# Input projection prologue: a separate buffer for the first block's scaled rows, an earlier load of the second block, and the load semaphores rebalanced

A Trainium2 kernel in raw Bass, reviewed for correctness before it was run.

## The reference

~~~python
import jax, jax.numpy as jnp
from jax import lax
import numpy as np
D_MODEL = 1024
BATCH = 1
SEQ = 2048
DEPTH = 1
DEC_BATCH = 1
DEC_SEQ = 1024
PAST_LEN = 128
MIX_WIDTH = D_MODEL
A_HEADS = 4
A_HEAD_DIM = MIX_WIDTH // 8
A_WIDTH = A_HEADS * A_HEAD_DIM
B_GROUPS = 4
B_GROUP_DIM = MIX_WIDTH // 8
B_WIDTH = B_GROUPS * B_GROUP_DIM
POOL_WINDOWS = (2, 4, 8, 16)
D_FF = ((8 * D_MODEL // 3 + 255) // 256) * 256
EPS = 1e-6
kernel_name = 'hybrid_fourier_pool_encoder'
def rmsnorm(x, g):
    xf = x.astype(jnp.float32)
    r = lax.rsqrt(jnp.mean(xf * xf, axis=-1, keepdims=True) + EPS)
    return (xf * r * g.astype(jnp.float32)).astype(x.dtype)
def fourier_mix(za, w_a):
    f = jnp.fft.fftn(za.astype(jnp.float32), axes=(1, 3), norm='ortho').real
    f = f.astype(za.dtype)
    return jnp.einsum('bshc,hcd->bshd', f, w_a)
def centred_mean(u, k):
    s = u.shape[1]
    cs = jnp.concatenate([jnp.zeros_like(u[:, :1]), jnp.cumsum(u, axis=1)], axis=1)
    t = jnp.arange(s)
    lo = jnp.clip(t - k // 2, 0, s)
    hi = jnp.clip(t + k // 2, 0, s)
    sums = jnp.take(cs, hi, axis=1) - jnp.take(cs, lo, axis=1)
    cnt = (hi - lo).astype(jnp.float32)
    return sums / cnt[None, :, None]
def pool_mix(zb, w_b, scale_b):
    zf = zb.astype(jnp.float32)
    pooled = jnp.stack([centred_mean(zf[:, :, g], POOL_WINDOWS[g]) for g in range(B_GROUPS)], axis=2)
    d = (pooled - zf).astype(zb.dtype)
    y = jnp.einsum('bsgc,gcd->bsgd', d, w_b)
    return y * scale_b.reshape(B_GROUPS, B_GROUP_DIM)
def encoder_layer(x, norm1_g, w_in, w_fourier, w_pool, pool_scale, w_out, norm2_g, w_gate, w_up, w_down):
    b, s, _ = x.shape
    h = rmsnorm(x, norm1_g)
    z = h @ w_in
    za = z[..., :A_WIDTH].reshape(b, s, A_HEADS, A_HEAD_DIM)
    zb = z[..., A_WIDTH:].reshape(b, s, B_GROUPS, B_GROUP_DIM)
    ya = fourier_mix(za, w_fourier).reshape(b, s, A_WIDTH)
    yb = pool_mix(zb, w_pool, pool_scale).reshape(b, s, B_WIDTH)
    x = x + jnp.concatenate([ya, yb], axis=-1) @ w_out
    h = rmsnorm(x, norm2_g)
    x = x + (jax.nn.silu(h @ w_gate) * (h @ w_up)) @ w_down
    return x
def trunk(x, norm1_g, w_in, w_fourier, w_pool, pool_scale, w_out, norm2_g, w_gate, w_up, w_down, normf_g):
    for l in range(DEPTH):
        x = encoder_layer(x, norm1_g[l], w_in[l], w_fourier[l], w_pool[l], pool_scale[l], w_out[l],
                          norm2_g[l], w_gate[l], w_up[l], w_down[l])
    return rmsnorm(x, normf_g)
def setup_inputs(seed: int = 0) -> dict:
    key = jax.random.key(seed)
    ks = jax.random.split(key, 16)
    f32 = jnp.float32
    def nrm(k, shape, fan_in):
        return jax.random.normal(k, shape, f32) * (fan_in ** -0.5)
    return {
        'x_prompt': jax.random.normal(ks[0], (BATCH, SEQ, D_MODEL), f32),
        'x_sample': jax.random.normal(ks[1], (DEC_BATCH, DEC_SEQ, D_MODEL), f32),
        'norm1_g': 1.0 + 0.02 * jax.random.normal(ks[2], (DEPTH, D_MODEL), f32),
        'w_in': nrm(ks[3], (DEPTH, D_MODEL, MIX_WIDTH), D_MODEL),
        'w_fourier': nrm(ks[4], (DEPTH, A_HEADS, A_HEAD_DIM, A_HEAD_DIM), A_HEAD_DIM),
        'w_pool': nrm(ks[5], (DEPTH, B_GROUPS, B_GROUP_DIM, B_GROUP_DIM), B_GROUP_DIM),
        'pool_scale': 1.0 + 0.02 * jax.random.normal(ks[6], (DEPTH, B_WIDTH), f32),
        'w_out': nrm(ks[7], (DEPTH, MIX_WIDTH, D_MODEL), MIX_WIDTH),
        'norm2_g': 1.0 + 0.02 * jax.random.normal(ks[8], (DEPTH, D_MODEL), f32),
        'w_gate': nrm(ks[9], (DEPTH, D_MODEL, D_FF), D_MODEL),
        'w_up': nrm(ks[10], (DEPTH, D_MODEL, D_FF), D_MODEL),
        'w_down': nrm(ks[11], (DEPTH, D_FF, D_MODEL), D_FF),
        'normf_g': 1.0 + 0.02 * jax.random.normal(ks[12], (D_MODEL,), f32),
    }
def reference(x_prompt, x_sample, norm1_g, w_in, w_fourier, w_pool, pool_scale, w_out, norm2_g, w_gate, w_up, w_down, normf_g):
    y_prompt = trunk(x_prompt, norm1_g, w_in, w_fourier, w_pool, pool_scale, w_out, norm2_g, w_gate, w_up, w_down, normf_g)
    y_sample = trunk(x_sample, norm1_g, w_in, w_fourier, w_pool, pool_scale, w_out, norm2_g, w_gate, w_up, w_down, normf_g)
    return (y_prompt, y_sample)
_drawn_inputs = setup_inputs
def setup_inputs(seed=0):
    import zlib
    import numpy as np
    out = dict(_drawn_inputs(seed))
    spreads = {}
    factors = {'norm1_g': 4.09, 'pool_scale': 5.19, 'norm2_g': 13.121, 'normf_g': 8.335}
    for name, (base, spread) in spreads.items():
        noise = np.random.default_rng([zlib.crc32(name.encode()), seed]).standard_normal(out[name].shape)
        drawn = base * np.exp(spread * noise) if base else spread * noise
        out[name] = __import__('jax').numpy.asarray(drawn.astype(out[name].dtype))
    for name, factor in factors.items():
        out[name] = (out[name] * factor).astype(out[name].dtype)
    return out
~~~

## The kernel before

This version passed the check below.

Parts that the change does not touch are left out, as marked.

~~~python
import math
from collections import namedtuple
from contextlib import ExitStack
import numpy as np
import concourse.bass as bass
from concourse import mybir
F32 = mybir.dt.float32
F32R = mybir.dt.float32r
ALU = mybir.AluOpType
ACT = mybir.ActivationFunctionType
P = 128
D = 1024
KT = D // P
SEQS = (2048, 1024)
TOKENS = sum(SEQS)
HALF = 512
EPS = 1e-6
HEADS = 4
WINDOWS = (2, 4, 8, 16)
PAD = max(WINDOWS) // 2
BASE = 256
D_FF = 2816
FT = D_FF // P
SCRATCH = (SEQS[0] // 2 + SEQS[0] // 4) + (SEQS[0] // 2 + 1)
DMA = 16
ROW = 4 * P
BLOCK = 2 * HALF
NB = TOKENS // BLOCK
A_ORDER = (0, 3, 4, 1, 5, 6, 2)
# ... lines 30 to 34 left out
SQUARE = 32
ROWS = P // SQUARE
# ... lines 37 to 71 left out
def edge_counts():
# ... lines 73 to 76 left out
    return np.tile(np.array(out, np.float32), (P, 1))
class Ahead:
    def __init__(self, nc, ctx):
        self.nc = nc
        self.bottom = -(-nc.sbuf_base // ROW) * ROW
        TW = table_places()[1]
        tables = self.bottom + 4 * (2 + HEADS) * P
        above = tables + 4 * TW
        self.tables_bytes = above - self.bottom
        def sb(name, shape, dt, offset):
            return nc.alloc_sbuf_tensor_at(name, shape, dt, offset=offset)
        def sem(name):
            return ctx.enter_context(nc.semaphore(name))
        K = 1024
        self.chan_loaded = sem("chan_loaded")
        self.tab_lo = sb("tab_lo", [P, TW], F32R, tables)
        self.tab_raw = sb("tab_raw", [P, TW], F32, tables)
        self.y_raw = [sb(f"y_raw{i}", [P, KT, 2 * P], F32, tables + 8 * K * i) for i in range(2)]
        self.zy = sb("zy", [P, HEADS * SEQS[0]], F32, above)
        self.xin = [sb("xin0", [P, 4, D], F32, above), sb("xin1", [P, 4, D], F32, tables)]
        self.chan = sb("chan", [P, 2, P], F32, above + 8 * K)
        self.wf = sb("wf", [P, HEADS, P], F32, above + 9 * K)
        at = above + 16 * K
        self.h_hi = [sb("h_hi0", [P, KT, HALF], F32R, at + 32 * K), sb("h_hi1", [P, KT, HALF], F32R, at)]
        self.h_lo = [sb("h_lo0", [P, KT, HALF], F32R, at + 48 * K), sb("h_lo1", [P, KT, HALF], F32R, at + 16 * K)]
        at += 32 * K
        self.tab_hi = sb("tab_hi", [P, TW], F32R, at)
        self.scratch_at = at + 4 * TW
        self.junk = sb("junk1", [P, D], mybir.dt.bfloat16, at + 32 * K)
        at = self.scratch_at + 4 * SCRATCH
        at = -(-at // ROW) * ROW
        self.w_place = at
        self.chan_w_at = (self.bottom + K, at + 18 * K + 2 * K + 768)
        at += 64 * K
        self.z_out = sb("z_out", [P, 2, HALF], F32, at)
        self.still = sb("still", [P, HALF], F32R, at)
        at += 4 * K
        self.folds_at = at
        at += 8 * K
        WIDE = HALF + PAD
        self.zb = sb("zb", [P, 4, PAD + WIDE + PAD], F32, at)
        at += 16 * (PAD + WIDE + PAD)
        self.zk = sb("zk", [P, 3, WIDE], F32, at)
        at += 12 * WIDE
        self.win = [sb(f"win{i}", [P, PAD + WIDE + PAD], F32, at + i * 4 * (PAD + WIDE + PAD)) for i in range(2)]
        at += 8 * (PAD + WIDE + PAD)
        self.edges = sb("edges", [P, sum(WINDOWS)], F32, at)
        at += 4 * sum(WINDOWS)
        assert at <= nc.sbuf_usable_end // ROW * ROW
        small = self.bottom
        self.eye1 = sb("eye1", [P, P], F32, small)
        self.gain1 = sb("gain1", [P, KT], F32, small + 512)
        self.warm = sb("warm", [P, 2], F32, small + 544)
        self.norm1 = [sb(f"{name}1", [P, 2, 4], F32, small + 576 + 32 * i)
                      for i, name in enumerate(("sumsq", "var", "std", "tmp", "rstd"))]
        self.gain2 = sb("gain2", [P, KT], F32, small + 768)
        self.gain_rows = sb("gain_rows", [P, KT], F32, small + 800)
        self.same_row = sb("same_row", [P, P], F32, small + K)
        self.norm_blocks = [sb(f"{name}_blocks", [P, HALF // SQUARE], F32, small + K + 512 + 64 * i)
                            for i, name in enumerate(("sumsq", "var", "std", "tmp", "rstd"))]
        self.x_turned = sb("x_turned", [P, 4, HALF], F32, self.folds_at)
        self.gain2_loaded = sem("gain2_loaded")
        self.w_out_raw = [sb(f"wout_raw{i}", [P, 2, 4, HALF], F32, above + 16 * K * i) for i in range(2)]
        self.pool_chain = sem("pool_chain")
        self.group_done = sem("group_done")
        self.tab_loaded = sem("tab_loaded")
        self.z_loaded = sem("zh_loaded0")
        self.row_loaded = [sem(f"row_loaded{i}") for i in range(KT)]
        self.y_loaded = sem("y_loaded")
        self.end = nc.sbuf_usable_end // ROW * ROW
        def kb(n):
            return self.bottom + n * K
        self.kb = kb
        self.below = lambda n: self.end - n * K
        self.zy1 = sb("zy1", [P, HEADS * SEQS[1]], F32, self.end - 16 * K)
        self.x1 = sb("x1", [P, 4, D], F32, self.end - 16 * K)
        self.h_out = sb("h_out", [P, 2, KT, P], F32, self.end - 24 * K)
        self.raw = sb("w_raw", [P, 2, 2 * D], F32, self.end - 48 * K)
        self.a_place = (kb(3), kb(151), kb(132), kb(28), kb(60), kb(52), kb(76))
        self.a_raw = [sb(f"a_raw{i}", [P, 4, HALF], F32, at) for i, at in enumerate(self.a_place)]
        self.bank = [ctx.enter_context(nc.psum_tensor(f"bank{i}", [P, HALF], F32)) for i in range(8)]
        self.z_ready = sem("z_ready")
        self.z_staged = sem("z_staged")
        self.chan_w_made = sem("chan_w_made")
        self.tab_ready = sem("tab_ready")
        self.pool_weights_made = sem("wb_made")
        self.pool_weights_staged = sem("wb_staged")
        self.cos_sin_ready = sem("cos_sin_ready")
        self.stage_done = sem("stage_done")
        self.z_stored = [sem(f"z_stored{i}") for i in range(4)]
        self.y_stored = [sem(f"y_stored{i}") for i in range(2)]
        self.d_stored = [sem(f"d_stored{i}") for i in range(2)]
        self.x1_stored = [sem(f"x1_stored{i}") for i in range(4)]
        self.h_stored = [sem(f"h_stored{i}") for i in range(2)]
        self.raw_loaded = [sem(f"raw_loaded{i}") for i in range(2)]
        self.a_loaded = [sem(f"a_loaded{i}") for i in range(7)]
        self.w_out_hi = sb("wout_hi", [P, 2, KT, HALF], F32R, kb(60))
        self.w_out_lo = [sb(f"wout_lo{i}", [P, 2, 4, HALF], F32R, kb(at)) for i, at in enumerate((167, 132))]
        self.y_hi = [sb(f"y_hi{t}", [P, KT, P], F32R, kb(at)) for t, at in enumerate((159, 100, 92, 104))]
        self.y_lo = [sb(f"y_lo{t}", [P, KT, P], F32R, kb(at)) for t, at in enumerate((163, 108, 96, 112))]
        self.w_hi_done = sem("wout_hi_done")
        self.w_ready = sem("wout_ready")
        self.y_hi_done = sem("y_hi_done")
        self.y_ready = sem("y_ready")
        assert self.end - 56 * K >= kb(150)
        self.pair_ready = sem("pair_ready")
        self.xn_ready = sem("xn_ready3")
        self.x1_ready = sem("x1_ready")
        self.transposed = sem("transposed3")
        self.h_staged = sem("h_staged3")
class Pooled:
    def __init__(self, ahead, y_scr):
        self.ahead, self.y_scr = ahead, y_scr
        self.chained = 0
# ... lines 191 to 203 left out
    def group(self, pool, j, g, own=None):
        ahead = self.ahead
        zk, win, edges = ahead.zk, own or ahead.win, ahead.edges
        WIDE = HALF + PAD
# ... lines 208 to 229 left out
                                                    win[b][:, lo + n // 2:hi + n // 2], ALU.add))
                n *= 2
            if begins:
                w = win[a][:, 2 * PAD:2 * PAD + k // 2]
                self.chain(pool, pool.tensor_tensor(w, w, edges[:, edge_at:edge_at + k // 2], ALU.mult))
            if ends:
                w = win[a][:, PAD + WIDE - k // 2:PAD + WIDE]
                self.chain(pool, pool.tensor_tensor(w, w, edges[:, edge_at + k // 2:edge_at + k], ALU.mult))
            b, a = a, b
            self.chain(pool, pool.tensor_tensor(win[a][:, PAD:PAD + WIDE], win[b][:, PAD:PAD + WIDE], zk[:, g - 1, :],
                                                ALU.subtract))
        first, last = (2 * PAD if begins else PAD), (PAD + WIDE if ends else WIDE)
        token = j * HALF + first - 2 * PAD
        pool.dma_start(self.y_scr[HEADS + g, :, token:token + last - first], win[a][:, first:last]).then_inc(ahead.d_stored[a], DMA)
        self.stores[a] += 1
        if ends:
            if g:
                pool.memset(zk[:, g - 1, 0:PAD], 0.0)
            pool.memset(z[:, 0:2 * PAD], 0.0).then_inc(ahead.group_done, 1)
        else:
            if g:
                pool.tensor_copy(zk[:, g - 1, 0:PAD], zk[:, g - 1, HALF:WIDE])
            pool.tensor_copy(z[:, 0:2 * PAD], z[:, HALF:HALF + 2 * PAD]).then_inc(ahead.group_done, 1)
        pool.wait_ge(ahead.group_done, j * 4 + g + 1)
def three_products(pe, out, w_hi, w_lo, m_hi, m_lo, first, last, **checks):
    pe.matmul(out, w_hi, m_hi, start=first, stop=False, **checks)
    pe.matmul(out, w_hi, m_lo, start=False, stop=False, **checks)
    return pe.matmul(out, w_lo, m_hi, start=False, stop=last, **checks)
def refined_rstd(dve, chain, done, std, var, tmp, rstd):
    dve.reciprocal(tmp, std).then_inc(chain, 1)
    dve.wait_ge(chain, done + 1)
    dve.scalar_tensor_tensor(out=rstd, in0=tmp, scalar=-0.5, in1=tmp, op0=ALU.mult, op1=ALU.mult).then_inc(chain, 1)
    dve.wait_ge(chain, done + 2)
    dve.tensor_tensor(rstd, rstd, var, ALU.mult).then_inc(chain, 1)
    dve.wait_ge(chain, done + 3)
    dve.scalar_tensor_tensor(out=rstd, in0=rstd, scalar=1.5, in1=tmp, op0=ALU.add, op1=ALU.mult).then_inc(chain, 1)
    dve.wait_ge(chain, done + 4)
def by_square(ap):
    return ap.rearrange("p (c a i) -> p a c i", a=ROWS, i=SQUARE)
def project_in(nc, ctx, ahead, mixer, pooled, x, w_in, g1, ident, z_scr, table, channel, w_fourier, edge):
    NJ = TOKENS // HALF
    def sem(name):
        return ctx.enter_context(nc.semaphore(name))
    w_hi = nc.alloc_sbuf_tensor_at("win_hi", [P, KT, D], F32R, offset=ahead.w_place)
    w_lo = nc.alloc_sbuf_tensor_at("win_lo", [P, KT, D], F32R, offset=ahead.w_place + 4 * KT * D)
    w_raw = nc.alloc_sbuf_tensor_at("win_raw", [P, KT, D], F32, offset=ahead.w_place + 4 * KT * D)
    xin, h_hi, h_lo, z_out = ahead.xin, ahead.h_hi, ahead.h_lo, ahead.z_out
    zb, zk, edges = ahead.zb, ahead.zk, ahead.edges
    WIDE = HALF + PAD
    junk, eye, gain, warm = ahead.junk, ahead.eye1, ahead.gain1, ahead.warm
    sumsq, var, std, tmp, rstd = ahead.norm1
    sumsq_blocks, var_blocks, std_blocks, tmp_blocks, rstd_blocks = ahead.norm_blocks
    gain_rows, same_row, x_turned = ahead.gain_rows, ahead.same_row, ahead.x_turned
    x_rows = xin[1]
    NBLK = HALF // SQUARE
    RUN = D // ROWS
    norm_bank = ahead.bank[7]
    tab_hi, tab_lo, tab_raw, parts = ahead.tab_hi, ahead.tab_lo, ahead.tab_raw, mixer.parts
    z_ps, t_ps = ahead.bank[:4], ahead.bank[4:]
    const_loaded = sem("const_loaded1")
    constants_made = sem("constants_made1")
    GAIN_MADE = DMA + ROWS * ROWS
    sums_made = sem("sums_made1")
    x_loaded = [sem(f"x_loaded{i}") for i in range(2)]
    x_first = [sem(f"x_first{i}") for i in range(2)] + x_loaded
    edge_loaded = sem("edge_loaded")
    tab_hi_done = sem("tab_hi_done")
    w_hi_done = sem("win_hi_done")
    w_ready = sem("win_ready")
    warm_ready = sem("warm_ready")
    left_scaled = sem("left_scaled")
    squares_done = sem("squares_done1")
    var_ready = sem("var_ready1")
    std_ready = sem("std_ready1")
    rstd_chain = sem("rstd_chain1")
    xn_ready = sem("xn_ready1")
    transposed = sem("transposed1")
    h_hi_done = sem("h_hi_done1")
    h_ready = sem("h_ready1")
    z_ready, z_staged = ahead.z_ready, ahead.z_staged
    z_stored = ahead.z_stored
    def row_part(t, side):
        return xin[0][:, t, :].rearrange("p (a s c i) -> p s a c i", a=ROWS, s=2, i=SQUARE)[:, side.start // HALF]
    def sync(sp):
        def load_x(j, slot):
            rows = x[bass.ds(j * HALF, HALF), :].rearrange("(b k) (a e) -> a k b e", k=SQUARE, a=ROWS)
            for a in range(ROWS):
                sp.dma_start(xin[slot][a * SQUARE:(a + 1) * SQUARE, :, :].rearrange("p q (b e) -> p (q b) e", e=RUN),
                             rows[a]).then_inc(x_loaded[slot], DMA)
        def store_z(j, c):
            sp.wait_ge(z_staged, j * KT + c + 1)
            sp.dma_start(z_scr[c, :, bass.ds(j * HALF, HALF)], z_out[:, c % 2, :]).then_inc(z_stored[c], DMA)
        for t in range(4):
            sp.dma_start(xin[0][:, t, :], x[t * P:(t + 1) * P, :]).then_inc(x_first[t], DMA)
        sp.dma_start(eye[:, :], ident).then_inc(const_loaded, DMA)
        for d in range(KT):
            for a in range(ROWS):
                first = a * RUN + d * SQUARE
                sp.dma_start(w_raw[a * SQUARE:(a + 1) * SQUARE, d, :], w_in[first:first + SQUARE, :]).then_inc(ahead.row_loaded[d], DMA)
        sp.wait_ge(transposed, KT)
        load_x(1, 1)
        sp.dma_start(edges[:, :], edge).then_inc(edge_loaded, DMA)
        with sp.Fori(0, NJ // 2 - 1) as it:
            for slot in range(2):
                sp.wait_ge(transposed, (it * 2 + slot + 1) * KT)
                load_x(it * 2 + slot + 2, slot)
                for c in range(HEADS):
                    store_z(it * 2 + slot, c)
        sp.wait_ge(transposed, (NJ - 1) * KT)
        sp.wait_ge(z_stored[0], SEQS[0] // HALF * DMA)
        sp.dma_start(ahead.zy[:, 0:SEQS[0]], z_scr[0, :, 0:SEQS[0]]).then_inc(ahead.z_loaded, DMA)
        sp.dma_start(ahead.chan[:, :, :], channel.rearrange("p (a c) -> p a c", a=2)).then_inc(ahead.chan_loaded, DMA)
        sp.dma_start(ahead.wf[:, :, :], w_fourier.rearrange("h c d -> c h d")).then_inc(ahead.chan_loaded, DMA)
        for c in range(HEADS):
            store_z(NJ - 2, c)
        sp.wait_ge(transposed, NJ * KT)
        sp.dma_start(tab_raw[:, :], table).then_inc(ahead.tab_loaded, DMA)
        for c in range(HEADS):
            store_z(NJ - 1, c)
    def gpsimd(pool):
        for a in range(ROWS):
            for m in range(ROWS):
                pool.wait_ge(constants_made, DMA + a * ROWS + m)
                pool.tensor_copy(gain[a * SQUARE:(a + 1) * SQUARE, :].rearrange("p (t m) -> p m t", m=ROWS)[:, m, :],
                                 gain_rows[m * SQUARE:(m + 1) * SQUARE, 2 * a:2 * a + 2]).then_inc(constants_made, 1)
        pool.wait_ge(constants_made, GAIN_MADE)
        pooled.begin(pool)
        pool.wait_ge(const_loaded, DMA)
        blocks = [slice(a * SQUARE, (a + 1) * SQUARE) for a in range(ROWS)]
        pool.tensor_tensor(same_row[:, blocks[0]], eye[:, blocks[0]], eye[:, blocks[1]], ALU.add).then_inc(constants_made, 1)
        for a in range(2, ROWS):
            pool.wait_ge(constants_made, GAIN_MADE + a - 1)
            pool.tensor_tensor(same_row[:, blocks[0]], same_row[:, blocks[0]], eye[:, blocks[a]], ALU.add).then_inc(constants_made, 1)
        pool.wait_ge(constants_made, GAIN_MADE + ROWS - 1)
        for a in range(1, ROWS):
            pool.tensor_copy(same_row[:, blocks[a]], same_row[:, blocks[0]]).then_inc(constants_made, 1)
        pool.wait_ge(edge_loaded, DMA)
        for j in range(NJ):
            for g in range(4 if j < NJ - 1 else 3):
                pool.wait_ge(z_staged, j * KT + HEADS + g + 1)
                pooled.group(pool, j, g)
    def scalar(act):
        def first_squares():
            for t in range(4):
                act.wait_ge(x_first[t], DMA)
                if t:
                    act.wait_ge(squares_done, t)
                act.activation(junk[:, :], xin[0][:, t, :], ACT.Square,
                               accum_out=sumsq[:, 0, t:t + 1]).then_inc(squares_done, 1)
                if t % 2:
                    act.wait_ge(var_ready, t // 2 + 1)
                    act.activation(std[:, 0, t - 1:t + 1], var[:, 0, t - 1:t + 1], ACT.Sqrt).then_inc(std_ready, 1)
        def squares(j, n, slot):
            act.wait_ge(x_loaded[slot], n * ROWS * DMA + DMA)
            for b in range(NBLK):
                q, run = b // 4, slice(b % 4 * RUN, (b % 4 + 1) * RUN)
                act.wait_ge(squares_done, 4 + (j - 1) * NBLK + max(b - 3, 0))
                act.activation(junk[:, run], xin[slot][:, q, run], ACT.Square,
                               accum_out=sumsq_blocks[:, b:b + 1]).then_inc(squares_done, 1)
        def root(j):
            act.wait_ge(var_ready, j + 2)
            act.activation(std_blocks[:, :], var_blocks[:, :], ACT.Sqrt).then_inc(std_ready, 1)
        def round_h(j, slot, d, first=False):
            act.wait_ge(transposed, j * KT + d + 1)
            act.activation(h_hi[slot][:, d, :], (t_ps[d % 4] if first else x_turned[:, d % 4, :])[:, :], ACT.Identity,
                           scale=gain[:, d:d + 1]).then_inc(h_hi_done, 1)
        def stage_z(j, c, first=False):
            act.wait_ge(z_ready, j * KT + c + 1)
            if c < HEADS:
                if c >= 2:
                    act.wait_ge(z_stored[c - 2], (j + 1) * DMA)
                elif not first:
                    act.wait_ge(z_stored[c + 2], j * DMA)
                act.activation(z_out[:, c % 2, :], z_ps[c % 4][:, :], ACT.Copy).then_inc(z_staged, 1)
                return
            g = c - HEADS
            if not first:
                act.wait_ge(ahead.group_done, j * 4 + (g - 3))
            staged = act.activation(zb[:, g, 2 * PAD:2 * PAD + HALF], z_ps[c % 4][:, :], ACT.Copy)
            if g:
                staged = act.activation(zk[:, g - 1, PAD:WIDE], z_ps[c % 4][:, :], ACT.Copy, scale=float(WINDOWS[g]))
            staged.then_inc(z_staged, 1)
        def step(j, n_next, slot, first=False):
            squares(j + 1, n_next, 1 - slot)
            before = 5 if first else 3
            for c in range(before):
                stage_z(j, c, first)
                if c == before - 1:
                    root(j + 1)
            for k in range(max(KT - before, 4)):
                for d in range(2 * k, min(2 * k + 2, KT)):
                    round_h(j + 1, 1 - slot, d)
                if before + k < KT:
                    stage_z(j, before + k, first)
        act.dma_start(gain_rows[:, :], g1).then_inc(constants_made, DMA)
        act.wait_ge(warm_ready, 1)
        act.activation(warm[:, 1:2], warm[:, 0:1], ACT.Sqrt)
        first_squares()
        for d in range(KT):
            act.wait_ge(ahead.row_loaded[d], ROWS * DMA)
            act.activation(w_hi[:, d, :], w_raw[:, d, :], ACT.Copy).then_inc(w_hi_done, 1)
            if d == 0:
                act.wait_ge(rstd_chain, 2 * 4)
                for side, done in ((slice(0, HALF), left_scaled), (slice(HALF, D), xn_ready)):
                    act.activation(by_square(x_rows[:, 2, side]), row_part(2, side), ACT.Copy, scale=rstd[:, 0, 2:3]).then_inc(done, 1)
                act.wait_ge(constants_made, GAIN_MADE)
            round_h(0, 0, d, first=True)
        step(0, 1, 0, first=True)
        with act.Fori(0, (NJ - 2) // 2) as it:
            step(it * 2 + 1, it + 1, 1)
            step(it * 2 + 2, it + 2, 0)
        act.wait_ge(ahead.tab_loaded, DMA)
        for c in range(KT - 1):
            stage_z(NJ - 1, c)
            if c < 4:
                act.activation(tab_hi[:, parts[c]], tab_raw[:, parts[c]], ACT.Copy).then_inc(tab_hi_done, 1)
        mixer.copy_channel_weights(act, 0)
        act.wait_ge(z_ready, NJ * KT)
        mixer.copy_channel_weights(act, 1)
        stage_z(NJ - 1, KT - 1)
    def vector(dve):
        def rows_norm(tiles, count, squares):
            dve.wait_ge(squares_done, squares)
            dve.tensor_scalar(var[:, 0, tiles], sumsq[:, 0, tiles], 1.0 / D, EPS, ALU.mult, ALU.add).then_inc(var_ready, 1)
            dve.wait_ge(std_ready, count + 1)
            refined_rstd(dve, rstd_chain, count * 4, std[:, 0, tiles], var[:, 0, tiles], tmp[:, 0, tiles], rstd[:, 0, tiles])
        def norm(j, slot):
            dve.wait_ge(sums_made, j)
            dve.tensor_scalar(var_blocks[:, :], norm_bank[:, 0:NBLK], 1.0 / D, EPS, ALU.mult, ALU.add).then_inc(var_ready, 1)
            dve.wait_ge(std_ready, j + 2)
            refined_rstd(dve, rstd_chain, (j + 1) * 4, std_blocks[:, :], var_blocks[:, :], tmp_blocks[:, :], rstd_blocks[:, :])
            for q in range(4):
                part = xin[slot][:, q, :].rearrange("p (b e) -> p b e", e=RUN)
                dve.tensor_tensor(part, part, rstd_blocks[:, 4 * q:4 * q + 4].unsqueeze(2).broadcast_to([P, 4, RUN]),
                                  ALU.mult).then_inc(xn_ready, 1)
        def turn(j, slot, d):
            if d == 0:
                dve.wait_ge(xn_ready, j * 4 + 4)
            dve.wait_ge(h_ready, j * KT + max(d - 3, 0))
            runs = xin[slot][:, :, :].rearrange("p q (b e) -> p (q b) e", e=RUN)
            dve.transpose(x_turned[:, d % 4, :].rearrange("p (b k) -> p b k", k=SQUARE),
                          runs[:, :, d * SQUARE:(d + 1) * SQUARE]).then_inc(transposed, 1)
        def rest_of_h(j, slot, d, first=False):
            dve.wait_ge(h_hi_done, j * KT + d + 1)
            dve.scalar_tensor_tensor(out=h_lo[slot][:, d, :], in0=(t_ps[d % 4] if first else x_turned[:, d % 4, :])[:, :],
                                     scalar=gain[:, d:d + 1], in1=h_hi[slot][:, d, :].bitcast(F32), op0=ALU.mult,
                                     op1=ALU.subtract).then_inc(h_ready, 1)
        def step(j, slot):
            norm(j + 1, 1 - slot)
            for d in range(3):
                turn(j + 1, 1 - slot, d)
            for d in range(KT):
                rest_of_h(j + 1, 1 - slot, d)
                if d + 3 < KT:
                    turn(j + 1, 1 - slot, d + 3)
        dve.memset(warm[:, 0:1], 1.0).then_inc(warm_ready, 1)
        dve.memset(ahead.still[:, :].bitcast(F32), 0.0).then_inc(warm_ready, 1)
        rows_norm(slice(0, 2), 0, 2)
        for t in range(2):
            dve.tensor_scalar(by_square(x_rows[:, t, :]), xin[0][:, t, :].rearrange("p (a c i) -> p a c i", a=ROWS, i=SQUARE),
                              rstd[:, 0, t:t + 1], None, ALU.mult).then_inc(xn_ready, 1)
        rows_norm(slice(2, 4), 1, 4)
        for side, done in ((slice(0, HALF), left_scaled), (slice(HALF, D), xn_ready)):
            dve.tensor_scalar(by_square(x_rows[:, 3, side]), row_part(3, side), rstd[:, 0, 3:4], None, ALU.mult).then_inc(done, 1)
        dve.wait_ge(constants_made, GAIN_MADE)
        for d in range(KT):
# ... lines 496 to 511 left out
    def tensor(pe):
        def transposes(d):
# ... lines 514 to 517 left out
            for t in range(4):
                mm = pe.transpose(t_ps[d % 4][:, t * P:(t + 1) * P], x_rows[:, t, d * P:(d + 1) * P], eye[:, :])
            mm.then_inc(transposed, 1)
        def row_sums(j):
            pe.wait_ge(squares_done, 4 + j * NBLK)
            if isinstance(j, int):
                pe.wait_ge(constants_made, GAIN_MADE + 2 * (ROWS - 1))
            pe.matmul(norm_bank[:, 0:NBLK], same_row[:, :], sumsq_blocks[:, :], start=True, stop=True).then_inc(sums_made, 1)
        def product(slot, c, d):
# ... lines 527 to 543 left out
        pe.wait_ge(warm_ready, 2)
        pe.wait_ge(x_first[0], DMA)
        warm_up(9)
        pe.wait_ge(const_loaded, DMA)
        for t in range(2):
            pe.wait_ge(xn_ready, t + 1)
            for d in range(4):
                pe.transpose(t_ps[d][:, t * P:(t + 1) * P], x_rows[:, t, d * P:(d + 1) * P], eye[:, :])
        warm_up(2)
        pe.wait_ge(left_scaled, 2)
        for d in range(4):
            for t in range(2, 4):
                mm = pe.transpose(t_ps[d][:, t * P:(t + 1) * P], x_rows[:, t, d * P:(d + 1) * P], eye[:, :])
            mm.then_inc(transposed, 1)
        warm_up(2)
# ... lines 559 to 594 left out
class Mixer:
    def __init__(self, nc, ahead, ctx):
        places, TW = table_places()
        top = levels(max(SEQS))
        SMAX = max(SEQS)
        NCOL = 4
        def plan(S):
# ... lines 602 to 620 left out
            for i, (f, part) in enumerate(tiles):
                M = next((M for M in lv if fold_at[M, part] <= f < fold_at[M, part] + M // 4 // P), BASE)
# ... lines 623 to 633 left out
        UV = max(len(p["tiles"]) for p in plans)
        NF = max(p["n_fold"] for p in plans)
        CREDIT = 4
# ... lines 637 to 650 left out
        self.fold_chain = ctx.enter_context(nc.semaphore("fold_chain"))
        self.fold_done = ctx.enter_context(nc.semaphore("fold_done"))
        self.ch_ready = ctx.enter_context(nc.semaphore("ch_ready"))
# ... lines 654 to 660 left out
        self.chan_w_ready = ctx.enter_context(nc.semaphore("chan_w_ready"))
# ... lines 662 to 668 left out
    def level_differences(self, dve, q, h, level):
        (places, TW, top, SMAX, NCOL, plans, UV, NF, CREDIT, ch0, fold0, chain0, stage0, tok0, parts) = self.plan_values
        p = plans[q]
        S, L, M = SEQS[q], len(p["levels"]), p["levels"][level]
# ... lines 673 to 680 left out
    def level_source(self, q, h, level):
        S = SEQS[q]
# ... lines 683 to 730 left out
def mix(nc, ctx, ahead, mixer, pooled, w_out, z_scr, y_scr, w_pool, pool_gain, g2):
    (places, TW, top, SMAX, NCOL, plans, UV, NF, CREDIT, ch0, fold0, chain0, stage0, tok0, parts) = mixer.plan_values
    K = 1024
    W_OUT_TILES = (0, 1, 2)
    def sb(name, shape, dt, at):
        return nc.alloc_sbuf_tensor_at(name, shape, dt, offset=ahead.w_place + at)
    def sem(name):
        return ctx.enter_context(nc.semaphore(name))
# ... lines 739 to 749 left out
    WIN = PAD + HALF + PAD + PAD
# ... lines 751 to 759 left out
    BASE_PLACE = 2
# ... lines 761 to 777 left out
    def sync(sp):
        def load_head(q, h):
            S = SEQS[q]
# ... lines 781 to 816 left out
    def scalar(act):
# ... lines 818 to 823 left out
        for q, S in enumerate(SEQS):
            p = plans[q]
            G, L = len(p["groups"]), len(p["levels"])
# ... lines 827 to 878 left out
    def vector(dve):
# ... lines 880 to 894 left out
        def outputs(q, h, level):
            S, L, M = SEQS[q], len(plans[q]["levels"]), plans[q]["levels"][level]
# ... lines 897 to 951 left out
    def tensor(pe):
# ... lines 953 to 956 left out
        def channel_products(q, h, g, first=False):
            p = plans[q]
            G = len(p["groups"])
# ... lines 960 to 978 left out
        def level_products(q, h, level):
            p = plans[q]
            M = p["levels"][level]
# ... lines 982 to 992 left out
        def body(q, h, following):
            p = plans[q]
            G = len(p["groups"])
# ... lines 996 to 1037 left out
def project_out(nc, ctx, ahead, y_scr, x, x1_scr, ha_scr):
    NT = TOKENS // P
    PAIR = 2 * P
    LAST = NT // 2 - 1
# ... lines 1042 to 1044 left out
    def sem(name):
        return ctx.enter_context(nc.semaphore(name))
# ... lines 1047 to 1057 left out
    T_PARTS = ((0, 0), (1, 1), (0, 1), (1, 0))
# ... lines 1059 to 1066 left out
    U = sb("u_sum", [P, HALF], F32, kb(1))
# ... lines 1068 to 1070 left out
    w_ready, y_hi_done, y_ready = ahead.w_ready, ahead.y_hi_done, ahead.y_ready
    x_loaded = [sem(f"x3_loaded{i}") for i in range(4)]
    tile_ready = sem("tile_ready")
    pair_ready, x1_ready, xn_ready = ahead.pair_ready, ahead.x1_ready, ahead.xn_ready
# ... lines 1075 to 1086 left out
    READY_AT = {A11: 1, S1: 2, A12: 3, S2: 4, A22: 5, S3: 6, S4: 7}
# ... lines 1088 to 1108 left out
    def sync(sp, feed):
# ... lines 1110 to 1112 left out
        def load_x(m, slot):
            sp.dma_start(x1[:, slot, :], x[bass.ds(m * P, P), :]).then_inc(x_loaded[slot], DMA)
        def store_x1(m, slot):
            sp.wait_ge(x1_ready, m * 2 + (3 - slot % 2 if not (isinstance(m, int) and m < 4) else 2))
# ... lines 1117 to 1181 left out
    def scalar(act, feed):
# ... lines 1183 to 1190 left out
        def round_v(n, k, par, v):
# ... lines 1192 to 1203 left out
            act.activation(v_hi[v][:, :, :], src, ACT.Copy).then_inc(y_hi_done, 1)
        def squares(m, slot, ready):
            act.wait_ge(x1_ready, ready)
            act.activation(xn[:, slot % 2, :], x1[:, slot, :], ACT.Square, accum_out=sumsq[:, slot:slot + 1]).then_inc(squares_done, 1)
# ... lines 1208 to 1236 left out
        round_t(T1)
        squares(0, 0, 2)
        root(0, 0)
        scaled(0, 0)
        round_y(3)
        round_t(T2)
        stage_h(0, 0)
        squares(1, 1, 4)
        root(1, 1)
        scaled(1, 1)
# ... lines 1247 to 1251 left out
        round_t(T3)
        squares(2, 2, 6)
        round_v(2, 1, 0, S4)
        root(2, 2)
        round_t(T4)
        def norms(n, k, par):
            slot = 2 * (1 - par)
            round_v(n, k, par, A22)
            scaled(n * 2 - 2, slot)
            squares(n * 2 - 1, slot + 1, n * 4)
            root(n * 2 - 1, slot + 1)
            copy_product(n)
        def pair(n, k, par):
# ... lines 1265 to 1272 left out
            for v in (S2, A12, S3):
                round_v(after, k_after, 1 - par, v)
            squares(n * 2, 2 * par, n * 4 + 3)
            round_v(after, k_after, 1 - par, S4)
            root(n * 2, 2 * par)
# ... lines 1278 to 1281 left out
        feed.round_a(0, 0)
        squares(NT - 3, 1, LAST * 4)
        root(NT - 3, 1)
        copy_product(LAST)
# ... lines 1286 to 1294 left out
        feed.round_a(0, 2)
        squares(NT - 2, 2, 2 * NT - 1)
        act.wait_ge(pair_ready, product_of(LAST, 5))
        feed.round_w(0, 0, 0, 3)
        root(NT - 2, 2)
        squares(NT - 1, 3, 2 * NT)
        feed.round_a(0, 3)
        root(NT - 1, 3)
# ... lines 1303 to 1320 left out
    def vector(dve, feed):
# ... lines 1322 to 1354 left out
        def residual_half(t, c):
            dve.wait_ge(x_loaded[t], DMA)
            dve.wait_ge(tile_ready, 5 if (t, c) == (3, 0) else t + 1)
            dve.tensor_tensor(x1[:, t, c * HALF:(c + 1) * HALF], o_ps[(t % 2) * 2 + c][:, :],
# ... lines 1359 to 1364 left out
        def u_sums(n, k, par):
# ... lines 1366 to 1370 left out
            for tile in range(2):
                dve.wait_ge(x_loaded[2 * par + tile], k * DMA + DMA)
            for i, (tile, c) in enumerate(((0, 1), (1, 0))):
                at = quarter(par, tile, c)
# ... lines 1375 to 1482 left out
        STORED = NT // 4 * DMA
# ... lines 1484 to 1529 left out
    def tensor(pe, feed):
# ... lines 1531 to 1563 left out
        W = ((w_hi[:, 0, 0:4, :], w_lo[0][:, 0, :, :]), (t_hi[T1], t_lo[T1]), (t_hi[T2], t_lo[T2]),
             (w_hi[:, 0, 4:8, :], w_lo[1][:, 0, :, :]), (t_hi[T3], t_lo[T3]), (w_hi[:, 1, 4:8, :], w_lo[1][:, 1, :, :]),
             (t_hi[T4], t_lo[T4]))
        BANK = (0, 2, 1, 0, 3, 2, 3)
        MORE = (False, False, False, True, False, True, True)
# ... lines 1569 to 1617 left out
def ffn(nc, ctx, ahead, x1_scr, ha_scr, s_scr, w_gate, w_up, w_down, gf, out):
    NK = FT // 2
    TILES = NB * FT
    PASSES = (
# ... lines 1622 to 1630 left out
    SUM_AT = (1, 2, 3, 4, 0, 5, 6)
    NPASS = len(PASSES)
    PRODUCTS = NPASS * NB
    STEPS = PRODUCTS * NK
    CHUNKS = (slice(0, 4), slice(4, 8), slice(8, NK))
    STAGES = 3
    LEAD = 5
    HEAD_DONE, ALL_DONE = 4, 6
    def sb(name, shape, dt, offset):
        return nc.alloc_sbuf_tensor_at(name, shape, dt, offset=offset)
    def sem(name):
        return ctx.enter_context(nc.semaphore(name))
# ... lines 1643 to 1739 left out
    LAST = PRODUCTS - 1
    NT = TOKENS // P
    STORED, H_STORED = NT // 4 * DMA, NT // 4 * (3 * DMA)
# ... lines 1743 to 1870 left out
    def scalar(act):
# ... lines 1872 to 1944 left out
        def down():
# ... lines 1946 to 1952 left out
            def round_t(n):
# ... lines 1954 to 1965 left out
                act.activation(t_hi[k][:, :], staged[r][:, 0, :], ACT.Copy).then_inc(t_hi_done, 1)
            def squares(i, b, half, q, before):
                one = columns(b, half).start + q
                act.wait_ge(acc_added, before)
# ... lines 1970 to 2001 left out
            for s in range(STEPS):
# ... lines 2003 to 2020 left out
                if NB * HEAD_DONE + 2 <= g < NB * HEAD_DONE + 2 + NB:
                    done = g - 2
                    if k < 4:
                        squares(HEAD_DONE, done % NB, 0, k, added_by(done))
                if NB * ALL_DONE + 1 <= g:
                    done = g - 1
                    if 2 <= k < 6:
                        squares(ALL_DONE, done % NB, 1, k - 2, added_by(done))
            for q in range(4):
                one = columns(NB - 1, 1).start + q
# ... lines 2031 to 2412 left out
def encoder(nc, x, w_in, w_fourier, w_pool, w_out, w_gate, w_up, w_down, g1, g2, gf, pool_gain,
            table, channel, edge, ident, out):
    def scratch(name, shape):
        return nc.dram_tensor(name, shape, F32, kind="Internal").ap()
# ... lines 2417 to 2463 left out
def kernel(x_prompt, x_sample, norm1_g, w_in, w_fourier, w_pool, pool_scale, w_out, norm2_g, w_gate, w_up, w_down, normf_g):
# ... lines 2465 to 2493 left out
    args = [nc.dram_tensor(k, v.shape, mybir.dt.from_np(v.dtype), kind="ExternalInput").ap() for k, v in arrays.items()]
    out = nc.dram_tensor("out", (TOKENS, D), F32, kind="ExternalOutput").ap()
# ... lines 2496 to 2500 left out
~~~

## The change

The scaled rows of the first 512-token block move out of `xin[1]` into their own view `x_rows`, placed over `h_hi[1]`, which is idle until the second block is rounded. With `xin[1]` free from the start, the sync engine issues `load_x(1, 1)` directly behind the weight loads and does not wait for the first block's transposes. The fourth tile of the first block signals on `tab_loaded`, so that `x_loaded[1]` counts only whole-block loads, and the waits are adjusted to the new totals.

~~~diff
--- before.py
+++ after.py
@@ -133,8 +133,9 @@
         self.gain_rows = sb("gain_rows", [P, KT], F32, small + 800)
         self.same_row = sb("same_row", [P, P], F32, small + K)
         self.norm_blocks = [sb(f"{name}_blocks", [P, HALF // SQUARE], F32, small + K + 512 + 64 * i)
                             for i, name in enumerate(("sumsq", "var", "std", "tmp", "rstd"))]
+        self.x_rows = sb("x_rows", [P, 4, D], F32, above + 16 * K)
         self.x_turned = sb("x_turned", [P, 4, HALF], F32, self.folds_at)
         self.gain2_loaded = sem("gain2_loaded")
         self.w_out_raw = [sb(f"wout_raw{i}", [P, 2, 4, HALF], F32, above + 16 * K * i) for i in range(2)]
         self.pool_chain = sem("pool_chain")
@@ -279,9 +280,9 @@
     junk, eye, gain, warm = ahead.junk, ahead.eye1, ahead.gain1, ahead.warm
     sumsq, var, std, tmp, rstd = ahead.norm1
     sumsq_blocks, var_blocks, std_blocks, tmp_blocks, rstd_blocks = ahead.norm_blocks
     gain_rows, same_row, x_turned = ahead.gain_rows, ahead.same_row, ahead.x_turned
-    x_rows = xin[1]
+    x_rows = ahead.x_rows
     NBLK = HALF // SQUARE
     RUN = D // ROWS
     norm_bank = ahead.bank[7]
     tab_hi, tab_lo, tab_raw, parts = ahead.tab_hi, ahead.tab_lo, ahead.tab_raw, mixer.parts
@@ -290,9 +291,9 @@
     constants_made = sem("constants_made1")
     GAIN_MADE = DMA + ROWS * ROWS
     sums_made = sem("sums_made1")
     x_loaded = [sem(f"x_loaded{i}") for i in range(2)]
-    x_first = [sem(f"x_first{i}") for i in range(2)] + x_loaded
+    x_first = [sem(f"x_first{i}") for i in range(2)] + [x_loaded[0], ahead.tab_loaded]
     edge_loaded = sem("edge_loaded")
     tab_hi_done = sem("tab_hi_done")
     w_hi_done = sem("win_hi_done")
     w_ready = sem("win_ready")
@@ -325,9 +326,8 @@
         for d in range(KT):
             for a in range(ROWS):
                 first = a * RUN + d * SQUARE
                 sp.dma_start(w_raw[a * SQUARE:(a + 1) * SQUARE, d, :], w_in[first:first + SQUARE, :]).then_inc(ahead.row_loaded[d], DMA)
-        sp.wait_ge(transposed, KT)
         load_x(1, 1)
         sp.dma_start(edges[:, :], edge).then_inc(edge_loaded, DMA)
         with sp.Fori(0, NJ // 2 - 1) as it:
             for slot in range(2):
@@ -378,10 +378,10 @@
                                accum_out=sumsq[:, 0, t:t + 1]).then_inc(squares_done, 1)
                 if t % 2:
                     act.wait_ge(var_ready, t // 2 + 1)
                     act.activation(std[:, 0, t - 1:t + 1], var[:, 0, t - 1:t + 1], ACT.Sqrt).then_inc(std_ready, 1)
-        def squares(j, n, slot):
-            act.wait_ge(x_loaded[slot], n * ROWS * DMA + DMA)
+        def squares(j, loads, slot):
+            act.wait_ge(x_loaded[slot], loads)
             for b in range(NBLK):
                 q, run = b // 4, slice(b % 4 * RUN, (b % 4 + 1) * RUN)
                 act.wait_ge(squares_done, 4 + (j - 1) * NBLK + max(b - 3, 0))
                 act.activation(junk[:, run], xin[slot][:, q, run], ACT.Square,
@@ -409,9 +409,9 @@
             if g:
                 staged = act.activation(zk[:, g - 1, PAD:WIDE], z_ps[c % 4][:, :], ACT.Copy, scale=float(WINDOWS[g]))
             staged.then_inc(z_staged, 1)
         def step(j, n_next, slot, first=False):
-            squares(j + 1, n_next, 1 - slot)
+            squares(j + 1, n_next * ROWS * DMA + slot * DMA, 1 - slot)
             before = 5 if first else 3
             for c in range(before):
                 stage_z(j, c, first)
                 if c == before - 1:
@@ -437,9 +437,9 @@
         step(0, 1, 0, first=True)
         with act.Fori(0, (NJ - 2) // 2) as it:
             step(it * 2 + 1, it + 1, 1)
             step(it * 2 + 2, it + 2, 0)
-        act.wait_ge(ahead.tab_loaded, DMA)
+        act.wait_ge(ahead.tab_loaded, 2 * DMA)
         for c in range(KT - 1):
             stage_z(NJ - 1, c)
             if c < 4:
                 act.activation(tab_hi[:, parts[c]], tab_raw[:, parts[c]], ACT.Copy).then_inc(tab_hi_done, 1)
~~~

## The check

The check is the build for the chip, then a run in the instruction-level simulator with its race detector on. The run must end, and the outputs must be finite and agree with the reference within bounds. The ways it can end:

A. it passes
B. a data race: two accesses to the same memory (SBUF, PSUM or DRAM) that nothing orders, a PSUM bank conflict among them
C. a semaphore race: a wait that different increments can meet, or an increment or clear that is not ordered with a wait and can change what the wait sees
D. deadlock or hang: instructions wait on each other for ever, whether the build finds the cycle, the simulator stops, or the run times out
E. NaN or inf turns up in an output or on the way
F. wrong values: finite, but they differ from the reference by more than the check allows
G. a read of memory that was never written or still holds another tile's data, or an access out of bounds
H. the build refuses the kernel: no space, an operand or instruction that the hardware rules do not allow, or a check of the builder such as low-precision accumulation
I. the chip stops the program with an error

## The review, before the run

**The new place of `x_rows`.** It covers `above + 16K` to `above + 32K`, since `[P, 4, D]` in F32 is 16 KiB per partition. `xin[0]` ends at `above + 16K`, so the two are disjoint. The range is exactly `h_hi[1]`: `at` is `above + 16 * K` when that tensor is allocated. `zy` and `w_out_raw[1]` also cover it. Project_in loads only the first 8K of `zy`, and both views already shared these bytes with `h_hi[1]`.

**`x_rows` reads against `h_hi[1]` writes.** DVE and ACT write `x_rows`, and PE transposes read it. The first write to `h_hi[1]` is `round_h(1, 1, 0)` on ACT.
- That call waits for `transposed >= 9`.
- ACT has already passed `round_h(0, 0, 7, first=True)`, which waits for `transposed >= 8`.
- Only PE's first-block transposes can supply those eight counts. DVE's first `turn` follows `rest_of_h(0, 0, 7)`, which itself needs `h_hi_done` of 8.

So every PE read precedes the overwrite. The first block's own `h_hi` and `h_lo` use slot 0, at `above + 48K` and higher.

**The removed `sp.wait_ge(transposed, KT)`.** It kept `load_x(1, 1)` from overwriting `x_rows` inside `xin[1]`. `xin[1]` now has no earlier user. Its range starts at `bottom + 3K`, above the small constants, `same_row` and `norm_blocks`. The other views there (`tab_raw`, `tab_lo`, `y_raw` and `a_raw[0]` among them) come later. The `edges` load also moves earlier, but the views that share the bytes of `edges` at the end of the layout, such as `zy1` and `x1`, come later, and Pool waits on `edge_loaded`. The loop's first trip still waits for `transposed >= 8` before it refills `xin[0]`, whose rows have all been scaled and transposed by then.

**Counts on `x_loaded`.** One `load_x` adds 4 × 16 = 64.
- Slot 1 no longer gets the extra 16. Block 1 waits for 64, block 3 for 128 and block 5 for 192.
- Slot 0 keeps the 16 from tile 2. Block 2 waits for 80 and block 4 for 144.
- `n_next * ROWS * DMA + slot * DMA` gives these values: `slot=0` loads slot 1 with no offset, and `slot=1` loads slot 0 with 16.
- Block 3's load is issued after `transposed >= 16`. That follows ACT's wait for 64 through squares, `sums_made`, `norm` and `turn`, so early increments cannot meet the earlier wait.

**Counts on `tab_loaded`.** Tile 3 adds 16 at the start, and `first_squares` waits for 16. The table DMA adds 16 only after `transposed >= NJ * KT`, far behind that wait. The table wait became `2 * DMA`. Leaving it at 16 would have let ACT read `tab_raw` early. Using `x_loaded[1]` for tile 3 would now have been ambiguous, and the change avoids that.

**Bank 7.** It is both `norm_bank` and `t_ps[3]`. Squares of block 1 still come after all of ACT's first-block `round_h` calls in program order. Loading the data earlier therefore removes no ordering from `row_sums` on ACT's side.

**Types and layout.** `x_rows` has the shape and dtype of the old `xin[1]`, so `by_square`, `row_part` and the transposes are unchanged. F32 and F32R views over the same bytes already exist (`w_raw`/`w_lo`, `tab_raw`/`tab_lo`). The arithmetic is unchanged.

**Deadlock.** One wait is removed and none is added. The raised `tab_loaded` target is reached, since two DMAs signal it.

**Least trust.** `tab_loaded` belongs to `Ahead`, and parts of the code are not shown. A further wait there for `tab_loaded >= DMA` would now pass early and race with the table load. The visible consumer of the raw table is ACT. It signals `tab_hi_done` per part, which is the natural gate for DVE's remainder, and `tab_ready` exists to pass the result on. A hidden use of `xin[1]` as the row buffer, or a second tensor named `x_rows`, is also possible but unlikely.

Chances: A 88%, B 5%, C 2%, D 1%, E 0.5%, F 1%, G 1%, H 1%, I 0.5%.

Forecast: A

## The result

The version passed the check. It also gave the right result on a Trainium2 chip.

## An earlier try

An earlier version of this change failed with a semaphore race:

~~~text
SemaphoreRace: SP (I-303) increments semaphore 163:x_loaded1 from 16 to 32 and is not ordered after Activation (I-1757)'s wait for it >= 16, which can be met by SP (I-269) (incremented it to 16) and also by this update: on hardware the wait may pass after either.
~~~

From that version to this one:

~~~diff
--- before.py
+++ after.py
@@ -286,19 +286,19 @@
     RUN = D // ROWS
     norm_bank = ahead.bank[7]
     tab_hi, tab_lo, tab_raw, parts = ahead.tab_hi, ahead.tab_lo, ahead.tab_raw, mixer.parts
     z_ps, t_ps = ahead.bank[:4], ahead.bank[4:]
     const_loaded = sem("const_loaded1")
     constants_made = sem("constants_made1")
     GAIN_MADE = DMA + ROWS * ROWS
     sums_made = sem("sums_made1")
     x_loaded = [sem(f"x_loaded{i}") for i in range(2)]
-    x_first = [sem(f"x_first{i}") for i in range(2)] + x_loaded
+    x_first = [sem(f"x_first{i}") for i in range(2)] + [x_loaded[0], ahead.tab_loaded]
     edge_loaded = sem("edge_loaded")
     tab_hi_done = sem("tab_hi_done")
     w_hi_done = sem("win_hi_done")
     w_ready = sem("win_ready")
     warm_ready = sem("warm_ready")
     left_scaled = sem("left_scaled")
     squares_done = sem("squares_done1")
     var_ready = sem("var_ready1")
     std_ready = sem("std_ready1")
@@ -373,20 +373,20 @@
             for t in range(4):
                 act.wait_ge(x_first[t], DMA)
                 if t:
                     act.wait_ge(squares_done, t)
                 act.activation(junk[:, :], xin[0][:, t, :], ACT.Square,
                                accum_out=sumsq[:, 0, t:t + 1]).then_inc(squares_done, 1)
                 if t % 2:
                     act.wait_ge(var_ready, t // 2 + 1)
                     act.activation(std[:, 0, t - 1:t + 1], var[:, 0, t - 1:t + 1], ACT.Sqrt).then_inc(std_ready, 1)
-        def squares(j, n, slot):
-            act.wait_ge(x_loaded[slot], n * ROWS * DMA + DMA)
+        def squares(j, loads, slot):
+            act.wait_ge(x_loaded[slot], loads)
             for b in range(NBLK):
                 q, run = b // 4, slice(b % 4 * RUN, (b % 4 + 1) * RUN)
                 act.wait_ge(squares_done, 4 + (j - 1) * NBLK + max(b - 3, 0))
                 act.activation(junk[:, run], xin[slot][:, q, run], ACT.Square,
                                accum_out=sumsq_blocks[:, b:b + 1]).then_inc(squares_done, 1)
         def root(j):
             act.wait_ge(var_ready, j + 2)
             act.activation(std_blocks[:, :], var_blocks[:, :], ACT.Sqrt).then_inc(std_ready, 1)
         def round_h(j, slot, d, first=False):
@@ -404,19 +404,19 @@
                 return
             g = c - HEADS
             if not first:
                 act.wait_ge(ahead.group_done, j * 4 + (g - 3))
             staged = act.activation(zb[:, g, 2 * PAD:2 * PAD + HALF], z_ps[c % 4][:, :], ACT.Copy)
             if g:
                 staged = act.activation(zk[:, g - 1, PAD:WIDE], z_ps[c % 4][:, :], ACT.Copy, scale=float(WINDOWS[g]))
             staged.then_inc(z_staged, 1)
         def step(j, n_next, slot, first=False):
-            squares(j + 1, n_next, 1 - slot)
+            squares(j + 1, n_next * ROWS * DMA + slot * DMA, 1 - slot)
             before = 5 if first else 3
             for c in range(before):
                 stage_z(j, c, first)
                 if c == before - 1:
                     root(j + 1)
             for k in range(max(KT - before, 4)):
                 for d in range(2 * k, min(2 * k + 2, KT)):
                     round_h(j + 1, 1 - slot, d)
                 if before + k < KT:
@@ -432,19 +432,19 @@
                 act.wait_ge(rstd_chain, 2 * 4)
                 for side, done in ((slice(0, HALF), left_scaled), (slice(HALF, D), xn_ready)):
                     act.activation(by_square(x_rows[:, 2, side]), row_part(2, side), ACT.Copy, scale=rstd[:, 0, 2:3]).then_inc(done, 1)
                 act.wait_ge(constants_made, GAIN_MADE)
             round_h(0, 0, d, first=True)
         step(0, 1, 0, first=True)
         with act.Fori(0, (NJ - 2) // 2) as it:
             step(it * 2 + 1, it + 1, 1)
             step(it * 2 + 2, it + 2, 0)
-        act.wait_ge(ahead.tab_loaded, DMA)
+        act.wait_ge(ahead.tab_loaded, 2 * DMA)
         for c in range(KT - 1):
             stage_z(NJ - 1, c)
             if c < 4:
                 act.activation(tab_hi[:, parts[c]], tab_raw[:, parts[c]], ACT.Copy).then_inc(tab_hi_done, 1)
         mixer.copy_channel_weights(act, 0)
         act.wait_ge(z_ready, NJ * KT)
         mixer.copy_channel_weights(act, 1)
         stage_z(NJ - 1, KT - 1)
     def vector(dve):
~~~

## Which parts matter

Each of these was run through the same check:

- the change without its part at lines 294 to 294 (from `x_first = [sem(f"x_first{i}") for i in range(2)] + x_loaded`) of the kernel before: failed with a semaphore race ("SemaphoreRace: SP (I-303) increments semaphore 163:x_loaded1 from 16 to 32 and is not ordered after Activation (I-1757)'s wait for it >= 16, which can be met by SP (I-269) (incremented it to 16) and also by this update: on hardware the wait may pass after either.")
- the change without its part at lines 382 to 383 (from `def squares(j, n, slot):`) of the kernel before: deadlocked ("DeadlockException: Deadlock detected! / simulate(): machine quiescent with 51 timeline(s) still parked — deadlock: /   core 0 I-1342: parked on SemWait { wait: SyncWait { sync_type: semaphore, id: 116, ant_name: Some("z_staged"), wait_mode: sem_ge_imm, wait_value: Some(5), wait_reg: None }, receive_overhead_ns: 35 }")
- the change without its part at lines 413 to 441 (from `squares(j + 1, n_next, 1 - slot)`) of the kernel before: failed with a semaphore race ("SemaphoreRace: Activation (I-1798) waits for semaphore $163 x_loaded1 >= 1, which can be met by SP (I-303) (incremented it to 16) and also by SP (I-306) (incremented it to 64): on hardware the wait may pass after either.")

## Why

**The semaphore for tile 3.** The evidence decides this place. The old list, `[...] + x_loaded`, gave tile 3 the semaphore `x_loaded[1]`, and ACT waits on it with `act.wait_ge(x_first[t], DMA)`. In the old kernel `sp.wait_ge(transposed, KT)` stood before `load_x(1, 1)`. That wait guarded the bytes of `xin[1]`, and it also ordered the semaphore. Eight counts on `transposed` need the scaled rows of tiles 2 and 3, and those come after ACT's waits in `first_squares`.

With the wait gone, `load_x(1, 1)` can add to `x_loaded[1]` while ACT still waits for 16. The earlier try kept the old list and failed exactly there: "SP (I-303) increments semaphore 163:x_loaded1 from 16 to 32 and is not ordered after Activation (I-1757)'s wait for it >= 16". The run without the part at line 294 gave the same message. `[x_loaded[0], ahead.tab_loaded]` removes the second source.

**Why these two semaphores can be shared.** `x_loaded[0]` still carries tile 2's 16. Its next increments come from `load_x(2, 0)`, which follows `sp.wait_ge(transposed, (it * 2 + slot + 1) * KT)`, a wait for 8 in the first trip. PE reaches 8 only after `pe.wait_ge(left_scaled, 2)`, so ACT has passed its wait for 16. On `tab_loaded` the next increment is the table load, issued after `sp.wait_ge(transposed, NJ * KT)`, which is 48.

**The totals.** One `load_x` adds 4 × 16 = 64. Slot 1 is now free of the extra 16, and slot 0 keeps it. `n_next * ROWS * DMA + slot * DMA` gives 64, 128 and 192 for blocks 1, 3 and 5, and 80 and 144 for blocks 2 and 4. Each value is the full sum of the increments that the loads issued so far give that slot's semaphore. The next load into a slot waits for transposes that depend on the previous wait.

**The caller and callee belong together.** Without the new `squares` signature, the first call would wait for 64 × 64 + 16 = 4112, while three loads give at most 192. That wait precedes every `stage_z` in ACT's `step`. Pool's first group wait needs `z_staged` at 5, which ACT would raise only later, and the run deadlocked with a `z_staged` wait for 5 parked. Without the part at lines 413 to 441, the wait became `x_loaded1 >= 1`, and the tool reported that I-303 and I-306 can both meet it.

**The buffer.** `x_rows` lies on `h_hi[1]`, from `above + 16 * K` for 16 KiB. The first write to `h_hi[1]` is `round_h(1, 1, 0)`, which waits for `transposed` at 9. DVE's first `turn` supplies the ninth count, after the first block's transposes have finished reading `x_rows`.

`load_x(1, 1)` can now land while `xin[0]` is being read. The two blocks were already live together in the old loop, where block 2 loads while block 1 is in use, so they had to be disjoint.

**What is not settled.** The wait `act.wait_ge(ahead.tab_loaded, 2 * DMA)` was reverted only together with the call in `step`. With 16 there, the count from tile 3 would meet it and ACT could read `tab_raw` before the table landed; that slip alone was not run. Moving `x_rows` back onto `xin[1]` while the wait stays removed was not run either. No timing is shown, so a gain from the earlier load is not established.

## On a chip

This version was also right on a Trainium2 chip, but one correct run does not exercise every order in which DMAs can finish. The Trainium skill's page "DMA: Bandwidth & Descriptors" says that a semaphore rises engine by engine and that two DMAs in flight on one semaphore can meet a wait before the earlier data has landed. By that page the earlier try could have read tile 3 too soon on a chip (no chip run of it is shown). Here each of these waits is for the full total of what can have been issued on its semaphore by then, so it cannot be met early in that way.

## The review in hindsight

The forecast was right, and one step it rested on was the count of increments against waits: 64 per load, no extra 16 on slot 1, an extra 16 on slot 0. The review also saw that "Using `x_loaded[1]` for tile 3 would now have been ambiguous, and the change avoids that", which is the race the earlier try showed.

Two steps were left open that the code could close. "Slot 0 keeps the 16 from tile 2" gave the totals but did not say why `load_x(2, 0)` cannot meet ACT's wait for 16; the review names the wait for `transposed >= 8`, but only for the bytes of `xin[0]`. The chain through `left_scaled` and `transposed` is that reason. And "`xin[1]` now has no earlier user. Its range starts at `bottom + 3K`" checked the start of the range but not its end against `xin[0]`, which is now being read while the early load lands. The old loop already needed the two to be disjoint.

## What to carry to other kernels

When a wait is removed because its buffer hazard is gone, list what else it ordered, above all increments on a semaphore that two loads share. Give each load that may now be in flight at the same time its own semaphore, or wait only for the full total of all of them, and check that no further load can add to a semaphore before the wait on it has passed, unless that load is issued only after a wait for the increments that are counted. Then recompute every wait on both the old and the new semaphore, and change the helper and its callers together: here a half-changed pair gave a deadlock one way and a semaphore race the other.
